# A change to a kernel

A Trainium2 kernel in Tile for eight cores. Each change is traced through the code before it is run; then its result is given, and at the end why.

## The inputs

From the reference program:

~~~python
D_MODEL = 1024
BATCH = 1
SEQ = 256
DEPTH = 2
CHUNK = 64
WINDOW = 128
WIN_CHUNKS = WINDOW // CHUNK
WIN_KEYS = WIN_CHUNKS * CHUNK
ATTN_WIDTH = D_MODEL // 2
POOL_WIDTH = D_MODEL - ATTN_WIDTH
HEAD_DIM = 64
N_Q_HEADS = ATTN_WIDTH // HEAD_DIM
N_KV_HEADS = 2
Q_PER_KV = N_Q_HEADS // N_KV_HEADS
KV_WIDTH = N_KV_HEADS * HEAD_DIM
POOL_WINDOWS = (2, 4, 8, 16)
N_POOL_GROUPS = len(POOL_WINDOWS)
POOL_GROUP_WIDTH = POOL_WIDTH // N_POOL_GROUPS
IN_WIDTH = ATTN_WIDTH + 2 * KV_WIDTH + POOL_WIDTH
D_FF = 2816
N_EXPERTS = 8
TOP_K = 2
N_DENSE = (DEPTH + 1) // 2
N_MOE = DEPTH // 2
RMS_EPS = 1e-6
kernel_name = "hybrid_swa_sink_pool_moe_sandwich"
_drawn_inputs = setup_float32
def setup_float32(seed: int = 0) -> dict:
    key = jax.random.key(0)
    ks = jax.random.split(key, 20)
    f = jnp.float32
    def nrm(k, shape, fan_in):
        return jax.random.normal(k, shape, f) * (fan_in ** -0.5)
    def gain(k, shape):
        return 1.0 + 0.1 * jax.random.normal(k, shape, f)
    return {
        "x": jax.random.normal(ks[0], (BATCH, SEQ, D_MODEL), f),
        "pre_mix_gain": gain(ks[1], (DEPTH, D_MODEL)),
        "w_in": nrm(ks[2], (DEPTH, D_MODEL, IN_WIDTH), D_MODEL),
        "attn_sinks": jax.random.normal(ks[3], (DEPTH, N_Q_HEADS), f),
        "pool_w": nrm(ks[4], (DEPTH, N_POOL_GROUPS, POOL_GROUP_WIDTH, POOL_GROUP_WIDTH), POOL_GROUP_WIDTH),
        "pool_scale": gain(ks[5], (DEPTH, POOL_WIDTH)),
        "attn_out_gain": gain(ks[6], (DEPTH, ATTN_WIDTH)),
        "pool_out_gain": gain(ks[7], (DEPTH, POOL_WIDTH)),
        "w_out": nrm(ks[8], (DEPTH, D_MODEL, D_MODEL), D_MODEL),
        "post_mix_gain": gain(ks[9], (DEPTH, D_MODEL)),
        "pre_ffn_gain": gain(ks[10], (DEPTH, D_MODEL)),
        "post_ffn_gain": gain(ks[11], (DEPTH, D_MODEL)),
        "dense_w_gate": nrm(ks[12], (N_DENSE, D_MODEL, D_FF), D_MODEL),
        "dense_w_up": nrm(ks[13], (N_DENSE, D_MODEL, D_FF), D_MODEL),
        "dense_w_down": nrm(ks[14], (N_DENSE, D_FF, D_MODEL), D_FF),
        "moe_router": nrm(ks[15], (N_MOE, D_MODEL, N_EXPERTS), D_MODEL),
        "moe_w_gate": nrm(ks[16], (N_MOE, N_EXPERTS, D_MODEL, D_FF), D_MODEL),
        "moe_w_up": nrm(ks[17], (N_MOE, N_EXPERTS, D_MODEL, D_FF), D_MODEL),
        "moe_w_down": nrm(ks[18], (N_MOE, N_EXPERTS, D_FF, D_MODEL), D_FF),
    }
def setup_float32(seed=0):
    import zlib
    import numpy as np
    out = dict(_drawn_inputs(seed))
    spreads = {}
    factors = {}
    for name, (base, spread) in spreads.items():
        noise = np.random.default_rng([zlib.crc32(name.encode()), seed]).standard_normal(out[name].shape)
        drawn = base * np.exp(spread * noise) if base else spread * noise
        out[name] = __import__('jax').numpy.asarray(drawn.astype(out[name].dtype))
    for name, factor in factors.items():
        out[name] = (out[name] * factor).astype(out[name].dtype)
    return out
def setup_inputs():
    return {k: jnp.asarray(v).astype(jnp.bfloat16) for k, v in setup_float32(0).items()}
~~~

## The kernel

This version passes the check below.

~~~python
import ml_dtypes
import numpy as np
from concourse import bass, mybir
BF = mybir.dt.bfloat16
F16 = mybir.dt.float16
F32 = mybir.dt.float32
ACT = mybir.ActivationFunctionType
ALU = mybir.AluOpType
AX = mybir.AxisListType
C8 = ("core_a", "core_b", "hbm")
G8 = [list(range(8))]
EPS = 1e-6
CAP = 128
FF = 2816
ASC = 2.0**-6
def input_shard_spec():
    return {
        "pool_w": (None, ("core_a", "core_b"), None, "hbm"),
        "pool_scale": (None, C8),
        "attn_sinks": (None, C8),
        "dense_w_gate": (None, None, C8),
        "dense_w_up": (None, None, C8),
        "dense_w_down": (None, C8, None),
        "moe_w_gate": (None, C8, None, None),
        "moe_w_up": (None, C8, None, None),
        "moe_w_down": (None, C8, None, None),
    }
def _tables():
    p = np.arange(128)
    bias = np.zeros((8, 128, 384), np.float32)
    for h in range(8):
        slope = 2.0 ** -(h + 1)
        for a, off in ((0, 0), (1, 128)):
            nk = 128 if a == 0 else 256
            t = a * 128 + p[:, None]
            s = np.arange(nk)[None, :]
            n = t // 64
            ok = (s // 64 == n) | (s // 64 == n - 1)
            bias[h, :, off : off + nk] = np.where(ok, -slope * np.abs(t - s), -1e30)
    pt = np.zeros((8, 128, 384), np.float32)
    for c in range(8):
        w = (2, 4, 8, 16)[c // 2]
        t = np.arange(256)
        cnt = np.minimum(t + 1, w)
        m = ((t[None, :] - t[:, None] >= 0) & (t[None, :] - t[:, None] < w)) / cnt[None, :]
        m = m - np.eye(256)
        pt[c, :, 0:256] = m[0:128, :]
        pt[c, :, 256:384] = m[128:256, 128:256]
    c16 = np.zeros((128, 128 + 64), np.float32)
    c16[:, 0:128] = np.eye(128)
    for a in range(2):
        for i in range(16):
            c16[p % 16 == i, 128 + a * 32 + a * 16 + i] = 1.0 / ASC
    cb = np.zeros((128, 384), np.float32)
    cb[:, 0:128] = (p[:, None] // 64) == (p[None, :] // 64)
    cb[:, 128:256] = p[:, None] < p[None, :]
    cb[:, 256:384] = 1.0
    c32 = np.zeros((128, 128 + CAP), np.float32)
    c32[:, 0:128] = (p[:, None] % 32) == (p[None, :] % 32)
    c32[:, 128:] = np.arange(CAP)[None, :]
    return (
        bias.astype(ml_dtypes.bfloat16),
        pt.astype(np.float16),
        c16.astype(np.float16),
        cb.astype(ml_dtypes.bfloat16),
        c32,
    )
def kernel(tc, ins, outs):
    nc = tc.nc
    out = outs[0]
    tb_bias, tb_pt, tb_16, tb_b, tb_32 = [nc.inline_tensor(t, name=f"tab{i}") for i, t in enumerate(_tables())]
    pid = nc.sync.partition_id()
    with tc.sbuf_pool(name="sb", bufs=1) as sb, tc.psum_pool(name="ps", bufs=1) as ps:
        def bank(k, name, dt=F32, cols=512):
            return ps.tile([128, cols], dt, name=name, tag=f"b{k}")
        nc.scalar.preload_act_table_set("natural_log_exp_and_others")
        epst = sb.tile([128, 1], F32, name="epst")
        nc.vector.memset(epst[:], EPS)
        x0 = sb.tile([128, 2, 1024], BF, name="x0", tag="big", bufs=5)
        xsrc = ins["x"][0].rearrange("(a p) d -> p a d", p=128)
        nc.sync.dma_start(out=x0[:, 0], in_=xsrc[:, 0])
        nc.scalar.dma_start(out=x0[:, 1], in_=xsrc[:, 1])
        c16 = sb.tile([128, 192], F16, name="c16")
        nc.scalar.dma_start(out=c16[:], in_=tb_16[:, :])
        ident = c16[:, 0:128]
        gp = sb.tile([128, 8], F32, name="gp")
        with nc.allow_non_contiguous_dma(reason="small"):
            nc.gpsimd.dma_start(out=gp[:], in_=ins["pre_mix_gain"][0].rearrange("(k p) -> p k", p=128))
        def load_win(l):
            w = sb.tile([128, 8, 320], BF, name=f"win{l}", tag="win", bufs=2)
            src = ins["w_in"][l].rearrange("(k p) f -> p k f", p=128)
            nc.sync.dma_start(out=w[:, :, 0:64], in_=src[:, :, bass.ds(pid * 64, 64)])
            nc.sync.dma_start(out=w[:, :, 64:128], in_=src[:, :, bass.ds((pid // 4) * 64 + 512, 64)])
            nc.sync.dma_start(out=w[:, :, 128:192], in_=src[:, :, bass.ds((pid // 4) * 64 + 640, 64)])
            nc.sync.dma_start(out=w[:, :, 192:320], in_=src[:, :, bass.ds((pid // 2) * 128 + 768, 128)])
            return w
        def load_wout(l):
            w = sb.tile([128, 8, 1024], BF, name=f"wout{l}", tag="wout")
            nc.sync.dma_start(out=w[0:64], in_=ins["w_out"][l, 0:512].rearrange("(r p) f -> p r f", p=64))
            nc.sync.dma_start(out=w[64:128], in_=ins["w_out"][l, 512:1024].rearrange("(r p) f -> p r f", p=64))
            return w
        win = [load_win(0)]
        c32 = sb.tile([128, 128 + CAP], F32, name="c32")
        nc.scalar.dma_start(out=c32[:], in_=tb_32[:, :])
        cb = sb.tile([128, 384], BF, name="cb")
        nc.scalar.dma_start(out=cb[:], in_=tb_b[:, :])
        bias = sb.tile([128, 384], BF, name="bias")
        nc.sync.dma_start(out=bias[:], in_=tb_bias[bass.ds(pid, 1)].rearrange("o p f -> p (o f)"))
        pt = sb.tile([128, 384], F16, name="pt")
        nc.sync.dma_start(out=pt[:], in_=tb_pt[bass.ds(pid, 1)].rearrange("o p f -> p (o f)"))
        poolw = sb.tile([128, 2, 64], BF, name="poolw")
        psc = sb.tile([128, 2], F32, name="psc")
        snk = sb.tile([128, 2], F32, name="snk")
        yg = sb.tile([128, 2, 8], F32, name="yg")
        with nc.allow_non_contiguous_dma(reason="small"):
            nc.scalar.dma_start(out=poolw[:], in_=ins["pool_w"].rearrange("l o p f -> p l (o f)"))
            nc.gpsimd.dma_start(out=snk[:], in_=ins["attn_sinks"].rearrange("l o -> o l").broadcast_to([128, 2]))
            nc.gpsimd.dma_start(out=psc[64:128], in_=ins["pool_scale"].rearrange("l p -> p l"))
            for l in range(2):
                nc.gpsimd.dma_start(out=yg[0:64, l], in_=ins["attn_out_gain"][l].rearrange("(r p) -> p r", p=64))
                nc.gpsimd.dma_start(out=yg[64:128, l], in_=ins["pool_out_gain"][l].rearrange("(r p) -> p r", p=64))
        wout = [load_wout(0)]
        xo_b = sb.tile([128, 256], BF, name="xo_b")
        for j in range(4):
            nc.sync.dma_start(
                out=xo_b[j * 32 : (j + 1) * 32, :], in_=ins["x"][0, bass.ds(pid * 32, 32), j * 256 : (j + 1) * 256]
            )
        gL = {}
        def load_gain(key, l):
            g = sb.tile([128, 256], BF, name=f"g_{key}{l}")
            for j in range(4):
                nc.scalar.dma_start(
                    out=g[j * 32 : (j + 1) * 32, :],
                    in_=ins[key][l : l + 1, j * 256 : (j + 1) * 256].broadcast_to([32, 256]),
                )
            gL[key, l] = g
        load_gain("post_mix_gain", 0)
        load_gain("pre_ffn_gain", 0)
        load_gain("post_ffn_gain", 0)
        dg = sb.tile([128, 8, 352], BF, name="dg", tag="dgu", bufs=2)
        nc.sync.dma_start(out=dg[:], in_=ins["dense_w_gate"][0].rearrange("(k p) f -> p k f", p=128))
        du = sb.tile([128, 8, 352], BF, name="du", tag="dgu", bufs=2)
        nc.sync.dma_start(out=du[:], in_=ins["dense_w_up"][0].rearrange("(k p) f -> p k f", p=128))
        dd = sb.tile([128, 3, 1024], BF, name="dd", tag="dd")
        nc.sync.dma_start(out=dd[:, 0:2], in_=ins["dense_w_down"][0, 0:256].rearrange("(k p) f -> p k f", p=128))
        nc.sync.dma_start(out=dd[0:96, 2], in_=ins["dense_w_down"][0, 256:352])
        load_gain("pre_mix_gain", 1)
        win.append(load_win(1))
        wout.append(load_wout(1))
        load_gain("post_mix_gain", 1)
        load_gain("pre_ffn_gain", 1)
        load_gain("post_ffn_gain", 1)
        wr = sb.tile([128, 8, 8], BF, name="wr")
        with nc.allow_non_contiguous_dma(reason="small"):
            nc.scalar.dma_start(out=wr[:], in_=ins["moe_router"][0].rearrange("(k p) e -> p k e", p=128))
        CH = [(0, 6), (6, 12), (12, 17), (17, 22)]
        wg = [sb.tile([128, 8, (e - b) * 128], BF, name=f"wg{b}") for b, e in CH]
        wu = [sb.tile([128, 8, (e - b) * 128], BF, name=f"wu{b}") for b, e in CH]
        WD = [(0, 3, "wdp", 1), (3, 2, "dgu", 2), (5, 2, "dgu", 2), (7, 3, "dd", 1), (10, 2, "win", 2), (12, 2, "win", 2), (14, 8, "wout", 1)]
        sg = ins["moe_w_gate"][0, 0].rearrange("(k p) f -> p k f", p=128)
        su = ins["moe_w_up"][0, 0].rearrange("(k p) f -> p k f", p=128)
        sd = ins["moe_w_down"][0, 0].rearrange("(k p) f -> p k f", p=128)
        for c, (b, e) in enumerate(CH):
            f = slice(b * 128, e * 128)
            nc.sync.dma_start(out=wg[c][:, 0:4], in_=sg[:, 0:4, f])
            nc.sync.dma_start(out=wg[c][:, 4:8], in_=sg[:, 4:8, f])
            nc.sync.dma_start(out=wu[c][:, 0:4], in_=su[:, 0:4, f])
            nc.sync.dma_start(out=wu[c][:, 4:8], in_=su[:, 4:8, f])
        wd = {}
        for b, n, tag, nb in WD:
            w = sb.tile([128, n, 1024], BF, name=f"wd{b}", tag=tag, bufs=nb)
            for i in range(n):
                wd[b + i] = w[:, i]
            for i in range(0, n, 2):
                e = min(n, i + 2)
                nc.sync.dma_start(out=w[:, i:e], in_=sd[:, b + i : b + e])
        n_id = [0]
        def t(shape, dt, tag):
            n_id[0] += 1
            return sb.tile(shape, dt, name=f"{tag}_{n_id[0]}", tag=tag)
        def bcast(dst, src, tag, **kw):
            with tc.collective(replica_groups=G8, shared_outs=[dst], sems=1) as cc:
                (r,) = cc.sems
                inc = cc.remote_dma_broadcast_einops(dst, src, remote_sem=r, **kw)
                cc.wait_inc(r, inc, acquire=[dst])
        def inv_sqrt(src, scale, shape, tag):
            ln = t(shape, F32, tag + "_ln")
            nc.scalar.activation(ln[:], src, ACT.Ln, scale=scale, bias=epst[:])
            r = t(shape, F32, tag)
            nc.scalar.activation(r[:], ln[:], ACT.Exp, scale=-0.5)
            return r
        def row_rstd(src):
            sq = t([128, 256], BF, "junk")
            ss = t([128, 1], F32, "ss")
            nc.scalar.activation(sq[:], src, ACT.Square, accum_out=ss[:])
            pss = bank(7, f"pss{n_id[0]}")
            nc.tensor.matmul(pss[:, 0:1], lhsT=c32[:, 0:128], rhs=ss[:], start=True, stop=True)
            return inv_sqrt(pss[:, 0:1], 1.0 / 1024, [128, 1], "rstd")
        def add_normed(x_old, f, key, l, odt=F32):
            r = row_rstd(f)
            rg = t([128, 256], F32, "rg")
            nc.vector.scalar_tensor_tensor(rg[:], f, r[:, 0:1], gL[key, l][:], op0=ALU.mult, op1=ALU.mult)
            xn = t([128, 256], odt, f"x{key}{l}")
            nc.vector.tensor_tensor(xn[:], rg[:], x_old, op=ALU.add)
            return xn
        def normed_h(x, key, l):
            r = row_rstd(x[:])
            h = t([128, 256], F16, f"h{key}{l}")
            nc.vector.scalar_tensor_tensor(h[:], x[:], r[:, 0:1], gL[key, l][:], op0=ALU.mult, op1=ALU.mult)
            return h
        def own_T(h, tag):
            pT = bank(6, f"pT{tag}", F16, 256)
            for c2 in range(2):
                nc.tensor.transpose(pT[:, c2 * 128 : (c2 + 1) * 128], h[:, c2 * 128 : (c2 + 1) * 128], ident)
            hT = t([128, 256], F16, f"hTo{tag}")
            nc.vector.tensor_copy(hT[:], pT[:, 0:256])
            return hT
        def gather_T(hT, tag):
            hA = sb.tile([128, 8, 256], F16, name=f"hA{tag}", tag="big", bufs=5)
            bcast(hA[:], hT[:], tag, repeat="R p f -> S p R f")
            return hA
        def mix(l, rhs, proj_vu, x_old):
            w = win[l]
            pqk = bank(0, f"pqk{l}")
            for k in range(8):
                nc.tensor.matmul(pqk[:, 0:256], lhsT=w[:, k, 0:128], rhs=rhs(k), start=(k == 0), stop=(k == 7))
            pvu = bank(1, f"pvu{l}")
            proj_vu(pvu, w)
            qT = t([64, 256], F16, f"qT{l}")
            kT = t([64, 256], F16, f"kT{l}")
            nc.scalar.activation(qT[:], pqk[0:64, 0:256], ACT.Copy, scale=0.125)
            nc.vector.tensor_copy(kT[:], pqk[64:128, 0:256])
            vu = t([128, 2, 192], F16, f"vu{l}")
            nc.scalar.copy(vu[:, 0], pvu[:, 0:192])
            nc.vector.tensor_copy(vu[:, 1], pvu[:, 192:384])
            ppool = bank(6, f"ppool{l}")
            nc.tensor.matmul(ppool[:, 0:256], lhsT=vu[:, 0, 64:192], rhs=pt[:, 0:256], start=True, stop=False)
            nc.tensor.matmul(ppool[:, 128:256], lhsT=vu[:, 1, 64:192], rhs=pt[:, 256:384], start=False, stop=True)
            y = t([128, 8, 32], F16, f"y{l}")
            prob = []
            for a in range(2):
                nk = 128 * (a + 1)
                s = bank(2 + a, f"s{l}{a}")
                nc.tensor.matmul(s[:, 0:nk], lhsT=ident, rhs=bias[:, a * 128 : a * 128 + nk], start=True, stop=False)
                nc.tensor.matmul(s[:, 0:nk], lhsT=qT[:, a * 128 : (a + 1) * 128], rhs=kT[:, 0:nk], start=False, stop=True)
                m = t([128, 1], F32, f"m{a}")
                nc.vector.reduce_max(m[:], s[:, 0:nk], axis=AX.X)
                nm = t([128, 1], F32, f"nm{a}")
                nc.vector.tensor_scalar(nm[:], m[:], snk[:, l : l + 1], -1.0, op0=ALU.max, op1=ALU.mult)
                e = t([128, 256], F16, f"e{a}")
                sm = t([128, 1], F32, f"sm{a}")
                nc.scalar.activation(e[:, 0:nk], s[:, 0:nk], ACT.Exp, bias=nm[:], accum_out=sm[:])
                es = t([128, 1], F32, f"es{a}")
                nc.scalar.activation(es[:], snk[:, l : l + 1], ACT.Exp, bias=nm[:])
                den = t([128, 1], F32, f"den{a}")
                nc.vector.tensor_tensor(den[:], sm[:], es[:], op=ALU.add)
                ri = t([128, 1], F32, f"ri{a}")
                nc.vector.reciprocal(ri[:], den[:])
                pr = t([128, 256], F16, f"pr{a}")
                nc.vector.tensor_scalar(pr[:, 0:nk], e[:, 0:nk], ri[:, 0:1], None, op0=ALU.mult)
                prob.append(pr)
            pooled = t([128, 256], F16, f"pooled{l}")
            nc.scalar.copy(pooled[:], ppool[:, 0:256])
            pyp = bank(5, f"pyp{l}")
            nc.tensor.matmul(pyp[64:128, 0:256], lhsT=poolw[:, l, :], rhs=pooled[:], start=True, stop=True)
            yv = y[:].rearrange("p s t -> p (s t)")
            nc.vector.tensor_scalar(yv[64:128], pyp[64:128, 0:256], psc[64:128, l : l + 1], None, op0=ALU.mult)
            ppT = bank(4, f"ppT{l}", F16, 384)
            nc.tensor.transpose(ppT[:, 0:128], prob[0][:, 0:128], ident)
            for b in range(2):
                nc.tensor.transpose(ppT[:, 128 + b * 128 : 256 + b * 128], prob[1][:, b * 128 : (b + 1) * 128], ident)
            pT = t([128, 384], F16, f"pT{l}")
            nc.vector.tensor_copy(pT[:, 0:128], ppT[:, 0:128])
            nc.scalar.copy(pT[:, 128:384], ppT[:, 128:384])
            pya = bank(0, f"pya{l}")
            nc.tensor.matmul(pya[0:64, 0:128], lhsT=vu[:, 0, 0:64], rhs=pT[:, 0:128], start=True, stop=True)
            for b in range(2):
                nc.tensor.matmul(
                    pya[0:64, 128:256], lhsT=vu[:, b, 0:64], rhs=pT[:, 128 + b * 128 : 256 + b * 128], start=(b == 0), stop=(b == 1)
                )
            nc.vector.tensor_copy(yv[0:64], pya[0:64, 0:256])
            yr = t([128, 8, 32], F16, f"yr{l}")
            bcast(yr[:], y[:], f"y{l}", rearrange="R p S f -> S p R f")
            sq = t([128, 8, 32], BF, "ysq")
            nc.scalar.activation(sq[:], yr[:], ACT.Square)
            pss = bank(7, f"pyss{l}")
            for r in range(8):
                nc.tensor.matmul(pss[:, 0:32], lhsT=cb[:, 0:128], rhs=sq[:, r, :], start=(r == 0), stop=(r == 7))
            ygd = t([128, 8, 32], F32, "ygd")
            nc.vector.tensor_tensor(ygd[:], yr[:], yg[:, l, :].unsqueeze(2).broadcast_to([128, 8, 32]), op=ALU.mult)
            rs = inv_sqrt(pss[:, 0:32], 1.0 / 512, [128, 32], "yrs")
            yn = t([128, 8, 32], F16, "yn")
            nc.vector.tensor_tensor(yn[:], ygd[:], rs[:].unsqueeze(1).broadcast_to([128, 8, 32]), op=ALU.mult)
            po = bank(1, f"po{l}")
            for r in range(8):
                for j in range(4):
                    nc.tensor.matmul(
                        po[j * 32 : (j + 1) * 32, 0:256],
                        lhsT=yn[:, r, :],
                        rhs=wout[l][:, r, j * 256 : (j + 1) * 256],
                        start=(r == 0),
                        stop=(r == 7),
                        tile_position=(0, j * 32),
                    )
            return add_normed(x_old, po[:, 0:256], "post_mix_gain", l)
        def scatter_sum(part, tag):
            rv = sb.tile([128, 2, 1024], F16, name=f"rv{tag}", tag="big", bufs=5)
            bcast(rv[:], part[:], f"rv{tag}", rearrange="R (S i) a f -> S (R i) a f")
            pf = bank(2, f"pf{tag}")
            for a in range(2):
                for j in range(4):
                    nc.tensor.matmul(
                        pf[j * 32 : (j + 1) * 32, 0:256],
                        lhsT=c16[:, 128 + a * 32 : 160 + a * 32],
                        rhs=rv[:, a, j * 256 : (j + 1) * 256],
                        start=(a == 0),
                        stop=(a == 1),
                        tile_position=(0, j * 32),
                    )
            return pf[:, 0:256]
        ss0 = sb.tile([128, 2], F32, name="ss0")
        h0 = sb.tile([128, 2, 1024], F16, name="h0", tag="big", bufs=5)
        hT0 = sb.tile([128, 8, 256], F16, name="hT0", tag="big", bufs=5)
        nc.scalar.activation(h0[:, 0], x0[:, 0], ACT.Square, accum_out=ss0[:, 0:1])
        nc.vector.scalar_tensor_tensor(
            h0[:, 1], x0[:, 1], 1.0, x0[:, 1], op0=ALU.mult, op1=ALU.mult, accum_out=ss0[:, 1:2]
        )
        rs0 = inv_sqrt(ss0[:], 1.0 / 1024, [128, 2], "rs0")
        hh0 = sb.tile([128, 2, 1024], F16, name="hh0", tag="big", bufs=5)
        for a in range(2):
            nc.vector.tensor_scalar(hh0[:, a], x0[:, a], rs0[:, a : a + 1], None, op0=ALU.mult)
        pt0 = [bank(a, f"pt0{a}", F16, 1024) for a in range(2)]
        for a in range(2):
            for k in range(8):
                nc.tensor.transpose(pt0[a][:, k * 128 : (k + 1) * 128], hh0[:, a, k * 128 : (k + 1) * 128], ident)
                if k % 2:
                    nc.vector.tensor_scalar(
                        hT0[:, k, a * 128 : (a + 1) * 128], pt0[a][:, k * 128 : (k + 1) * 128], gp[:, k : k + 1], None, op0=ALU.mult
                    )
                else:
                    nc.scalar.activation(
                        hT0[:, k, a * 128 : (a + 1) * 128], pt0[a][:, k * 128 : (k + 1) * 128], ACT.Copy, scale=gp[:, k : k + 1]
                    )
        def proj_vu0(pvu, w):
            for a in range(2):
                for k in range(8):
                    nc.tensor.matmul(
                        pvu[:, a * 192 : (a + 1) * 192],
                        lhsT=hT0[:, k, a * 128 : (a + 1) * 128],
                        rhs=w[:, k, 128:320],
                        start=(k == 0),
                        stop=(k == 7),
                    )
        x1 = mix(0, lambda k: hT0[:, k, :], proj_vu0, xo_b[:])
        hF = gather_T(own_T(normed_h(x1, "pre_ffn_gain", 0), "f0"), "f0")
        def nat(hA, k):
            j, c2 = k // 2, k % 2
            return hA[:, :, c2 * 128 + j * 32 : c2 * 128 + (j + 1) * 32]
        nc.scalar.preload_act_table_set("silu_and_others")
        actT = sb.tile([128, 3, 256], F16, name="dact")
        for m in range(3):
            n = 128 if m < 2 else 96
            pgu = bank(3 + m, f"pgu{m}")
            for wi, ww in enumerate((dg, du)):
                for k in range(8):
                    nc.tensor.matmul(
                        pgu[0:n, wi * 256 : (wi + 1) * 256],
                        lhsT=ww[:, k, m * 128 : m * 128 + n],
                        rhs=nat(hF, k),
                        start=(k == 0),
                        stop=(k == 7),
                    )
            th = t([128, 256], F32, "th")
            nc.scalar.activation(th[0:n], pgu[0:n, 0:256], ACT.Silu)
            for a in range(2):
                nc.vector.scalar_tensor_tensor(
                    actT[0:n, m, a * 128 : (a + 1) * 128].rearrange("p (r i) -> p r i", r=8),
                    th[0:n].rearrange("p (r b i) -> p b r i", r=8, b=2)[:, a],
                    ASC,
                    pgu[0:n, 256:512].rearrange("p (r b i) -> p b r i", r=8, b=2)[:, a],
                    op0=ALU.mult,
                    op1=ALU.mult,
                )
        nc.scalar.preload_act_table_set("natural_log_exp_and_others")
        part0 = sb.tile([128, 2, 1024], F16, name="part0", tag="big", bufs=5)
        for a in range(2):
            for hf in range(2):
                pd = bank((0, 1, 6, 7)[a * 2 + hf], f"pd{a}{hf}")
                for m in range(3):
                    n = 128 if m < 2 else 96
                    nc.tensor.matmul(
                        pd[:],
                        lhsT=actT[0:n, m, a * 128 : (a + 1) * 128],
                        rhs=dd[0:n, m, hf * 512 : (hf + 1) * 512],
                        start=(m == 0),
                        stop=(m == 2),
                    )
                if hf:
                    nc.scalar.copy(part0[:, a, hf * 512 : (hf + 1) * 512], pd[:])
                else:
                    nc.vector.tensor_copy(part0[:, a, hf * 512 : (hf + 1) * 512], pd[:])
        x2 = add_normed(x1[:], scatter_sum(part0, "0"), "post_ffn_gain", 0)
        hM = gather_T(own_T(normed_h(x2, "pre_mix_gain", 1), "m1"), "m1")
        def proj_vu1(pvu, w):
            for a in range(2):
                for k in range(8):
                    o = (k % 2) * 128 + (k // 2) * 32
                    for r in range(4):
                        nc.tensor.matmul(
                            pvu[r * 32 : (r + 1) * 32, a * 192 : (a + 1) * 192],
                            lhsT=hM[:, a * 4 + r, o : o + 32],
                            rhs=w[:, k, 128:320],
                            start=(k == 0),
                            stop=(k == 7),
                            tile_position=(0, r * 32),
                        )
        x3 = mix(1, lambda k: nat(hM, k), proj_vu1, x2[:])
        h = normed_h(x3, "pre_ffn_gain", 1)
        hTo = own_T(h, "e")
        hall = sb.tile([128, 2, 1024], F16, name="hall", tag="big", bufs=5)
        with tc.collective(replica_groups=G8, shared_outs=[hall[:]], sems=1) as cc:
            (r,) = cc.sems
            inc = 0
            for j in range(4):
                inc += cc.remote_dma_broadcast_einops(
                    hall[:, :, j * 256 : (j + 1) * 256],
                    h[j * 32 : (j + 1) * 32, :],
                    remote_sem=r,
                    repeat="R (a i) c -> S (R i) a c",
                    sizes={"a": 2},
                )
            cc.wait_inc(r, inc, acquire=[hall[:]])
        pl = bank(7, "pl")
        for k in range(8):
            j, c2 = k // 2, k % 2
            o = c2 * 128 + j * 32
            nc.tensor.matmul(pl[0:32, 0:8], lhsT=hTo[:, o : o + 32], rhs=wr[:, k, :], start=(k == 0), stop=(k == 7))
        lg = sb.tile([32, 8], F32, name="lg")
        nc.vector.tensor_copy(lg[:], pl[0:32, 0:8])
        mx = sb.tile([32, 8], F32, name="mx")
        nc.vector.max(mx[:], lg[:])
        nmx = sb.tile([32, 1], F32, name="nmx")
        nc.vector.tensor_scalar(nmx[:], mx[:, 0:1], -1.0, None, op0=ALU.mult)
        ex = sb.tile([32, 8], F32, name="ex")
        nc.scalar.activation(ex[:], lg[:], ACT.Exp, bias=nmx[:])
        nc.scalar.preload_act_table_set("silu_and_others")
        gm = sb.tile([32, 8], F32, name="gm")
        dn = sb.tile([32, 1], F32, name="dn")
        nc.vector.scalar_tensor_tensor(gm[:], lg[:], mx[:, 1:2], ex[:], op0=ALU.is_ge, op1=ALU.mult, accum_out=dn[:])
        rdn = sb.tile([32, 1], F32, name="rdn")
        nc.vector.reciprocal(rdn[:], dn[:])
        gt = sb.tile([32, 8], F32, name="gt")
        nc.vector.tensor_scalar(gt[:], gm[:], rdn[:, 0:1], None, op0=ALU.mult)
        ge = sb.tile([128, 2], F32, name="ge")
        bcast(ge[:], gt[:], "ge", rearrange="R (a i) S -> S (R i) a", sizes={"a": 2})
        mk = sb.tile([128, 2], BF, name="mk")
        nc.vector.tensor_scalar(mk[:], ge[:], 0.0, None, op0=ALU.is_gt)
        ppos = bank(7, "ppos")
        nc.tensor.matmul(ppos[:, 0:2], lhsT=cb[:, 128:256], rhs=mk[:], start=True, stop=False)
        nc.tensor.matmul(ppos[:, 1:2], lhsT=cb[:, 256:384], rhs=mk[:, 0:1], start=False, stop=True)
        pos = sb.tile([128, 2], F32, name="pos")
        nc.vector.tensor_copy(pos[:], ppos[:, 0:2])
        sel = sb.tile([128, 2, CAP], F16, name="sel")
        selg = sb.tile([128, 2, CAP], F16, name="selg")
        mk32 = sb.tile([128, 2], F32, name="mk32")
        nc.vector.tensor_copy(mk32[:], mk[:])
        for a in range(2):
            nc.vector.tensor_scalar(
                sel[:, a], c32[:, 128 : 128 + CAP], pos[:, a : a + 1], mk32[:, a : a + 1], op0=ALU.is_equal, op1=ALU.mult
            )
        hg = sb.tile([128, 8, CAP], F16, name="hg")
        for b in range(2):
            pg = bank(b, f"pg{b}")
            for k in range(4):
                for a in range(2):
                    nc.tensor.matmul(
                        pg[:, k * CAP : (k + 1) * CAP],
                        lhsT=hall[:, a, (b * 4 + k) * 128 : (b * 4 + k + 1) * 128],
                        rhs=sel[:, a],
                        start=(a == 0),
                        stop=(a == 1),
                    )
            if b:
                nc.scalar.copy(hg[:, 4:8], pg[:, 0 : 4 * CAP])
            else:
                nc.vector.tensor_copy(hg[:, 0:4], pg[:, 0 : 4 * CAP])
        for a in range(2):
            nc.vector.tensor_scalar(
                selg[:, a], c32[:, 128 : 128 + CAP], pos[:, a : a + 1], ge[:, a : a + 1], op0=ALU.is_equal, op1=ALU.mult
            )
        psT = bank(7, "psT", F16, 256)
        for a in range(2):
            nc.tensor.transpose(psT[0:CAP, a * 128 : (a + 1) * 128], selg[:, a], ident)
        sT = sb.tile([128, 2, 128], F16, name="sT")
        nc.vector.tensor_copy(sT[0:CAP], psT[0:CAP, 0:256])
        act = sb.tile([128, 22, CAP], F16, name="mact")
        py = [bank(4 + hf, f"py{hf}") for hf in range(2)]
        groups = [(0, 4), (4, 4), (8, 4), (12, 4), (16, 4), (20, 2)]
        for gi, (m0, gn) in enumerate(groups):
            pgt = bank(gi % 2, f"pgt{gi}")
            put = bank(2 + gi % 2, f"put{gi}")
            for pp, ww in ((pgt, wg), (put, wu)):
                for q in range(gn):
                    m = m0 + q
                    c = next(i for i, (b, e) in enumerate(CH) if b <= m < e)
                    o = (m - CH[c][0]) * 128
                    for k in range(8):
                        nc.tensor.matmul(
                            pp[:, q * CAP : (q + 1) * CAP], lhsT=ww[c][:, k, o : o + 128], rhs=hg[:, k], start=(k == 0), stop=(k == 7)
                        )
            n = gn * CAP
            th = t([128, 4 * CAP], F32, "mth")
            nc.scalar.activation(th[:, 0:n], pgt[:, 0:n], ACT.Silu)
            nc.vector.scalar_tensor_tensor(
                act[:, m0 : m0 + gn].rearrange("p m c -> p (m c)"), th[:, 0:n], ASC, put[:, 0:n], op0=ALU.mult, op1=ALU.mult
            )
            for q in range(gn):
                m = m0 + q
                for hf in range(2):
                    nc.tensor.matmul(
                        py[hf][0:CAP, :], lhsT=act[:, m], rhs=wd[m][:, hf * 512 : (hf + 1) * 512], start=(m == 0), stop=(m == 21)
                    )
        nc.scalar.preload_act_table_set("natural_log_exp_and_others")
        ye = sb.tile([128, 1024], F16, name="ye")
        nc.vector.tensor_copy(ye[0:CAP, 0:512], py[0][0:CAP, :])
        nc.scalar.copy(ye[0:CAP, 512:1024], py[1][0:CAP, :])
        part1 = sb.tile([128, 2, 1024], F16, name="part1", tag="big", bufs=5)
        for a in range(2):
            for hf in range(2):
                pq = bank(a * 2 + hf, f"pq{a}{hf}")
                nc.tensor.matmul(pq[:], lhsT=sT[0:CAP, a], rhs=ye[0:CAP, hf * 512 : (hf + 1) * 512], start=True, stop=True)
                if hf:
                    nc.scalar.copy(part1[:, a, hf * 512 : (hf + 1) * 512], pq[:])
                else:
                    nc.vector.tensor_copy(part1[:, a, hf * 512 : (hf + 1) * 512], pq[:])
        x4 = add_normed(x3[:], scatter_sum(part1, "1"), "post_ffn_gain", 1, odt=BF)
        ob = sb.tile([128, 2, 1024], BF, name="ob", tag="big", bufs=5)
        with tc.collective(replica_groups=G8, shared_outs=[ob[:]], sems=1) as cc:
            (r,) = cc.sems
            inc = 0
            for j in range(4):
                inc += cc.remote_dma_broadcast_einops(
                    ob[:, :, j * 256 : (j + 1) * 256],
                    x4[j * 32 : (j + 1) * 32, :],
                    remote_sem=r,
                    repeat="R (a i) c -> S (R i) a c",
                    sizes={"a": 2},
                )
            cc.wait_inc(r, inc, acquire=[ob[:]])
        ov = out[0].rearrange("(r a i) d -> a r i d", r=8, a=2)
        nc.sync.dma_start(out=ov[0], in_=ob[:, 0])
        nc.scalar.dma_start(out=ov[1], in_=ob[:, 1])
~~~

## The check

Each version is built for the chip and then run in the instruction-level simulator with its race detector on. The run must end, and the outputs must be finite and agree with the reference within bounds. A version can fail by a data race, a semaphore race, a deadlock, NaN or inf, wrong values, a read of memory that it has not written, or a refusal by the build. The simulator fills memory that was never written with NaN and refuses most reads of bytes that still belong to an earlier tile. Tile gives a tile its slot at its first write; tiles of one tag take their slots in the order in which the code first writes them, while other ready work may be reordered; a deadlock over slots is found when the kernel is built.

## Change 1, to the kernel above

~~~diff
--- before.py
+++ after.py
@@ -70,12 +70,16 @@
     out = outs[0]
     tb_bias, tb_pt, tb_16, tb_b, tb_32 = [nc.inline_tensor(t, name=f"tab{i}") for i, t in enumerate(_tables())]
     pid = nc.sync.partition_id()
-    with tc.sbuf_pool(name="sb", bufs=1) as sb, tc.psum_pool(name="ps", bufs=1) as ps:
+    with tc.sbuf_pool(name="sb", bufs=1) as sb, tc.psum_pool(name="ps", bufs=1) as ps, tc.manual_schedule():
         def bank(k, name, dt=F32, cols=512):
             return ps.tile([128, cols], dt, name=name, tag=f"b{k}")
         nc.scalar.preload_act_table_set("natural_log_exp_and_others")
         epst = sb.tile([128, 1], F32, name="epst")
         nc.vector.memset(epst[:], EPS)
+        def after(dma, ins):
+            tc.add_manual_dep(
+                dma.ins, ins.ins.name, mybir.DependencyInfo(mybir.DependencyClass.Sync, mybir.DependencyReason.DATA), reason="pacing"
+            )
         x0 = sb.tile([128, 2, 1024], BF, name="x0", tag="big", bufs=5)
         xsrc = ins["x"][0].rearrange("(a p) d -> p a d", p=128)
         nc.sync.dma_start(out=x0[:, 0], in_=xsrc[:, 0])
@@ -89,91 +93,98 @@
         def load_win(l):
             w = sb.tile([128, 8, 320], BF, name=f"win{l}", tag="win", bufs=2)
             src = ins["w_in"][l].rearrange("(k p) f -> p k f", p=128)
-            nc.sync.dma_start(out=w[:, :, 0:64], in_=src[:, :, bass.ds(pid * 64, 64)])
+            d = nc.sync.dma_start(out=w[:, :, 0:64], in_=src[:, :, bass.ds(pid * 64, 64)])
             nc.sync.dma_start(out=w[:, :, 64:128], in_=src[:, :, bass.ds((pid // 4) * 64 + 512, 64)])
             nc.sync.dma_start(out=w[:, :, 128:192], in_=src[:, :, bass.ds((pid // 4) * 64 + 640, 64)])
             nc.sync.dma_start(out=w[:, :, 192:320], in_=src[:, :, bass.ds((pid // 2) * 128 + 768, 128)])
-            return w
+            win.append(w)
+            return d
         def load_wout(l):
             w = sb.tile([128, 8, 1024], BF, name=f"wout{l}", tag="wout")
-            nc.sync.dma_start(out=w[0:64], in_=ins["w_out"][l, 0:512].rearrange("(r p) f -> p r f", p=64))
-            nc.sync.dma_start(out=w[64:128], in_=ins["w_out"][l, 512:1024].rearrange("(r p) f -> p r f", p=64))
-            return w
-        win = [load_win(0)]
-        c32 = sb.tile([128, 128 + CAP], F32, name="c32")
-        nc.scalar.dma_start(out=c32[:], in_=tb_32[:, :])
-        cb = sb.tile([128, 384], BF, name="cb")
-        nc.scalar.dma_start(out=cb[:], in_=tb_b[:, :])
+            wout.append(w)
+            src = ins["w_out"][l].rearrange("(b r p) f -> b p r f", b=2, p=64)
+            return [
+                nc.sync.dma_start(out=w[b * 64 : (b + 1) * 64, q * 2 : q * 2 + 2], in_=src[b, :, q * 2 : q * 2 + 2])
+                for q in range(4)
+                for b in range(2)
+            ][0]
+        win, wout = [], []
+        load_win(0)
         bias = sb.tile([128, 384], BF, name="bias")
         nc.sync.dma_start(out=bias[:], in_=tb_bias[bass.ds(pid, 1)].rearrange("o p f -> p (o f)"))
         pt = sb.tile([128, 384], F16, name="pt")
         nc.sync.dma_start(out=pt[:], in_=tb_pt[bass.ds(pid, 1)].rearrange("o p f -> p (o f)"))
+        xo_b = sb.tile([128, 256], BF, name="xo_b")
+        nc.sync.dma_start(out=xo_b[:], in_=ins["x"][0, bass.ds(pid * 32, 32)].rearrange("t (j c) -> j t c", j=4))
+        c32 = sb.tile([128, 128 + CAP], F32, name="c32")
+        cb = sb.tile([128, 384], BF, name="cb")
         poolw = sb.tile([128, 2, 64], BF, name="poolw")
         psc = sb.tile([128, 2], F32, name="psc")
         snk = sb.tile([128, 2], F32, name="snk")
         yg = sb.tile([128, 2, 8], F32, name="yg")
+        wr = sb.tile([128, 8, 8], BF, name="wr")
+        gL = {}
         with nc.allow_non_contiguous_dma(reason="small"):
-            nc.scalar.dma_start(out=poolw[:], in_=ins["pool_w"].rearrange("l o p f -> p l (o f)"))
             nc.gpsimd.dma_start(out=snk[:], in_=ins["attn_sinks"].rearrange("l o -> o l").broadcast_to([128, 2]))
             nc.gpsimd.dma_start(out=psc[64:128], in_=ins["pool_scale"].rearrange("l p -> p l"))
+            nc.sync.dma_start(out=poolw[:], in_=ins["pool_w"].rearrange("l o p f -> p l (o f)"))
             for l in range(2):
                 nc.gpsimd.dma_start(out=yg[0:64, l], in_=ins["attn_out_gain"][l].rearrange("(r p) -> p r", p=64))
                 nc.gpsimd.dma_start(out=yg[64:128, l], in_=ins["pool_out_gain"][l].rearrange("(r p) -> p r", p=64))
-        wout = [load_wout(0)]
-        xo_b = sb.tile([128, 256], BF, name="xo_b")
-        for j in range(4):
-            nc.sync.dma_start(
-                out=xo_b[j * 32 : (j + 1) * 32, :], in_=ins["x"][0, bass.ds(pid * 32, 32), j * 256 : (j + 1) * 256]
-            )
-        gL = {}
-        def load_gain(key, l):
-            g = sb.tile([128, 256], BF, name=f"g_{key}{l}")
-            for j in range(4):
-                nc.scalar.dma_start(
-                    out=g[j * 32 : (j + 1) * 32, :],
-                    in_=ins[key][l : l + 1, j * 256 : (j + 1) * 256].broadcast_to([32, 256]),
+            nc.sync.dma_start(out=cb[:], in_=tb_b[:, :])
+            nc.sync.dma_start(out=c32[:], in_=tb_32[:, :])
+            for key, l in (
+                ("post_mix_gain", 0),
+                ("pre_ffn_gain", 0),
+                ("post_ffn_gain", 0),
+                ("pre_mix_gain", 1),
+                ("post_mix_gain", 1),
+                ("pre_ffn_gain", 1),
+                ("post_ffn_gain", 1),
+            ):
+                g = sb.tile([128, 256], BF, name=f"g_{key}{l}")
+                nc.gpsimd.dma_start(
+                    out=g[:], in_=ins[key][l].rearrange("(j c) -> j c", j=4).unsqueeze(1).broadcast_to([4, 32, 256])
                 )
-            gL[key, l] = g
-        load_gain("post_mix_gain", 0)
-        load_gain("pre_ffn_gain", 0)
-        load_gain("post_ffn_gain", 0)
+                gL[key, l] = g
+            nc.gpsimd.dma_start(out=wr[:], in_=ins["moe_router"][0].rearrange("(k p) e -> p k e", p=128))
+        load_wout(0)
         dg = sb.tile([128, 8, 352], BF, name="dg", tag="dgu", bufs=2)
-        nc.sync.dma_start(out=dg[:], in_=ins["dense_w_gate"][0].rearrange("(k p) f -> p k f", p=128))
         du = sb.tile([128, 8, 352], BF, name="du", tag="dgu", bufs=2)
-        nc.sync.dma_start(out=du[:], in_=ins["dense_w_up"][0].rearrange("(k p) f -> p k f", p=128))
         dd = sb.tile([128, 3, 1024], BF, name="dd", tag="dd")
-        nc.sync.dma_start(out=dd[:, 0:2], in_=ins["dense_w_down"][0, 0:256].rearrange("(k p) f -> p k f", p=128))
-        nc.sync.dma_start(out=dd[0:96, 2], in_=ins["dense_w_down"][0, 256:352])
-        load_gain("pre_mix_gain", 1)
-        win.append(load_win(1))
-        wout.append(load_wout(1))
-        load_gain("post_mix_gain", 1)
-        load_gain("pre_ffn_gain", 1)
-        load_gain("post_ffn_gain", 1)
-        wr = sb.tile([128, 8, 8], BF, name="wr")
-        with nc.allow_non_contiguous_dma(reason="small"):
-            nc.scalar.dma_start(out=wr[:], in_=ins["moe_router"][0].rearrange("(k p) e -> p k e", p=128))
+        def load_dense(ins_after):
+            d = nc.sync.dma_start(out=dg[:], in_=ins["dense_w_gate"][0].rearrange("(k p) f -> p k f", p=128))
+            after(d, ins_after)
+            nc.sync.dma_start(out=du[:], in_=ins["dense_w_up"][0].rearrange("(k p) f -> p k f", p=128))
+            nc.sync.dma_start(out=dd[:, 0:2], in_=ins["dense_w_down"][0, 0:256].rearrange("(k p) f -> p k f", p=128))
+            nc.sync.dma_start(out=dd[0:96, 2], in_=ins["dense_w_down"][0, 256:352])
         CH = [(0, 6), (6, 12), (12, 17), (17, 22)]
         wg = [sb.tile([128, 8, (e - b) * 128], BF, name=f"wg{b}") for b, e in CH]
         wu = [sb.tile([128, 8, (e - b) * 128], BF, name=f"wu{b}") for b, e in CH]
         WD = [(0, 3, "wdp", 1), (3, 2, "dgu", 2), (5, 2, "dgu", 2), (7, 3, "dd", 1), (10, 2, "win", 2), (12, 2, "win", 2), (14, 8, "wout", 1)]
-        sg = ins["moe_w_gate"][0, 0].rearrange("(k p) f -> p k f", p=128)
-        su = ins["moe_w_up"][0, 0].rearrange("(k p) f -> p k f", p=128)
-        sd = ins["moe_w_down"][0, 0].rearrange("(k p) f -> p k f", p=128)
-        for c, (b, e) in enumerate(CH):
-            f = slice(b * 128, e * 128)
-            nc.sync.dma_start(out=wg[c][:, 0:4], in_=sg[:, 0:4, f])
-            nc.sync.dma_start(out=wg[c][:, 4:8], in_=sg[:, 4:8, f])
-            nc.sync.dma_start(out=wu[c][:, 0:4], in_=su[:, 0:4, f])
-            nc.sync.dma_start(out=wu[c][:, 4:8], in_=su[:, 4:8, f])
         wd = {}
-        for b, n, tag, nb in WD:
-            w = sb.tile([128, n, 1024], BF, name=f"wd{b}", tag=tag, bufs=nb)
+        def moe_pieces():
+            sg = ins["moe_w_gate"][0, 0].rearrange("(k p) f -> p k f", p=128)
+            su = ins["moe_w_up"][0, 0].rearrange("(k p) f -> p k f", p=128)
+            sd = ins["moe_w_down"][0, 0].rearrange("(k p) f -> p k f", p=128)
+            for c, (b, e) in enumerate(CH):
+                f = slice(b * 128, e * 128)
+                for w, src in ((wg, sg), (wu, su)):
+                    for k in range(0, 8, 2):
+                        yield nc.sync.dma_start(out=w[c][:, k : k + 2], in_=src[:, k : k + 2, f])
+            for b, n, tag, nb in WD:
+                w = sb.tile([128, n, 1024], BF, name=f"wd{b}", tag=tag, bufs=nb)
+                for i in range(n):
+                    wd[b + i] = w[:, i]
+                for i in range(0, n, 2):
+                    e = min(n, i + 2)
+                    yield nc.sync.dma_start(out=w[:, i:e], in_=sd[:, b + i : b + e])
+        pieces = moe_pieces()
+        def prefetch(n, ins_after):
             for i in range(n):
-                wd[b + i] = w[:, i]
-            for i in range(0, n, 2):
-                e = min(n, i + 2)
-                nc.sync.dma_start(out=w[:, i:e], in_=sd[:, b + i : b + e])
+                d = next(pieces, None)
+                if d is not None and i == 0 and ins_after is not None:
+                    after(d, ins_after)
         n_id = [0]
         def t(shape, dt, tag):
             n_id[0] += 1
@@ -223,7 +234,9 @@
             w = win[l]
             pqk = bank(0, f"pqk{l}")
             for k in range(8):
-                nc.tensor.matmul(pqk[:, 0:256], lhsT=w[:, k, 0:128], rhs=rhs(k), start=(k == 0), stop=(k == 7))
+                mm = nc.tensor.matmul(pqk[:, 0:256], lhsT=w[:, k, 0:128], rhs=rhs(k), start=(k == 0), stop=(k == 7))
+                if l == 1 and k == 0:
+                    prefetch(7, mm)
             pvu = bank(1, f"pvu{l}")
             proj_vu(pvu, w)
             qT = t([64, 256], F16, f"qT{l}")
@@ -282,7 +295,11 @@
             yr = t([128, 8, 32], F16, f"yr{l}")
             bcast(yr[:], y[:], f"y{l}", rearrange="R p S f -> S p R f")
             sq = t([128, 8, 32], BF, "ysq")
-            nc.scalar.activation(sq[:], yr[:], ACT.Square)
+            ms = nc.scalar.activation(sq[:], yr[:], ACT.Square)
+            if l == 0:
+                load_dense(ms)
+            else:
+                prefetch(5, ms)
             pss = bank(7, f"pyss{l}")
             for r in range(8):
                 nc.tensor.matmul(pss[:, 0:32], lhsT=cb[:, 0:128], rhs=sq[:, r, :], start=(r == 0), stop=(r == 7))
@@ -309,7 +326,7 @@
             pf = bank(2, f"pf{tag}")
             for a in range(2):
                 for j in range(4):
-                    nc.tensor.matmul(
+                    mm = nc.tensor.matmul(
                         pf[j * 32 : (j + 1) * 32, 0:256],
                         lhsT=c16[:, 128 + a * 32 : 160 + a * 32],
                         rhs=rv[:, a, j * 256 : (j + 1) * 256],
@@ -317,6 +334,8 @@
                         stop=(a == 1),
                         tile_position=(0, j * 32),
                     )
+                    if tag == "0" and a == 0 and j == 0:
+                        prefetch(5, mm)
             return pf[:, 0:256]
         ss0 = sb.tile([128, 2], F32, name="ss0")
         h0 = sb.tile([128, 2, 1024], F16, name="h0", tag="big", bufs=5)
@@ -363,13 +382,16 @@
             pgu = bank(3 + m, f"pgu{m}")
             for wi, ww in enumerate((dg, du)):
                 for k in range(8):
-                    nc.tensor.matmul(
+                    mm = nc.tensor.matmul(
                         pgu[0:n, wi * 256 : (wi + 1) * 256],
                         lhsT=ww[:, k, m * 128 : m * 128 + n],
                         rhs=nat(hF, k),
                         start=(k == 0),
                         stop=(k == 7),
                     )
+                    if m == 0 and wi == 0 and k == 0:
+                        after(load_win(1), mm)
+                        load_wout(1)
             th = t([128, 256], F32, "th")
             nc.scalar.activation(th[0:n], pgu[0:n, 0:256], ACT.Silu)
             for a in range(2):
@@ -381,7 +403,6 @@
                     op0=ALU.mult,
                     op1=ALU.mult,
                 )
-        nc.scalar.preload_act_table_set("natural_log_exp_and_others")
         part0 = sb.tile([128, 2, 1024], F16, name="part0", tag="big", bufs=5)
         for a in range(2):
             for hf in range(2):
@@ -399,6 +420,7 @@
                     nc.scalar.copy(part0[:, a, hf * 512 : (hf + 1) * 512], pd[:])
                 else:
                     nc.vector.tensor_copy(part0[:, a, hf * 512 : (hf + 1) * 512], pd[:])
+        nc.scalar.preload_act_table_set("natural_log_exp_and_others")
         x2 = add_normed(x1[:], scatter_sum(part0, "0"), "post_ffn_gain", 0)
         hM = gather_T(own_T(normed_h(x2, "pre_mix_gain", 1), "m1"), "m1")
         def proj_vu1(pvu, w):
@@ -463,7 +485,7 @@
         sel = sb.tile([128, 2, CAP], F16, name="sel")
         selg = sb.tile([128, 2, CAP], F16, name="selg")
         mk32 = sb.tile([128, 2], F32, name="mk32")
-        nc.vector.tensor_copy(mk32[:], mk[:])
+        prefetch(100, nc.vector.tensor_copy(mk32[:], mk[:]))
         for a in range(2):
             nc.vector.tensor_scalar(
                 sel[:, a], c32[:, 128 : 128 + CAP], pos[:, a : a + 1], mk32[:, a : a + 1], op0=ALU.is_equal, op1=ALU.mult
@@ -514,13 +536,11 @@
             nc.vector.scalar_tensor_tensor(
                 act[:, m0 : m0 + gn].rearrange("p m c -> p (m c)"), th[:, 0:n], ASC, put[:, 0:n], op0=ALU.mult, op1=ALU.mult
             )
-            for q in range(gn):
-                m = m0 + q
-                for hf in range(2):
-                    nc.tensor.matmul(
-                        py[hf][0:CAP, :], lhsT=act[:, m], rhs=wd[m][:, hf * 512 : (hf + 1) * 512], start=(m == 0), stop=(m == 21)
-                    )
-        nc.scalar.preload_act_table_set("natural_log_exp_and_others")
+        for m in range(22):
+            for hf in range(2):
+                nc.tensor.matmul(
+                    py[hf][0:CAP, :], lhsT=act[:, m], rhs=wd[m][:, hf * 512 : (hf + 1) * 512], start=(m == 0), stop=(m == 21)
+                )
         ye = sb.tile([128, 1024], F16, name="ye")
         nc.vector.tensor_copy(ye[0:CAP, 0:512], py[0][0:CAP, :])
         nc.scalar.copy(ye[0:CAP, 512:1024], py[1][0:CAP, :])
@@ -533,6 +553,7 @@
                     nc.scalar.copy(part1[:, a, hf * 512 : (hf + 1) * 512], pq[:])
                 else:
                     nc.vector.tensor_copy(part1[:, a, hf * 512 : (hf + 1) * 512], pq[:])
+        nc.scalar.preload_act_table_set("natural_log_exp_and_others")
         x4 = add_normed(x3[:], scatter_sum(part1, "1"), "post_ffn_gain", 1, odt=BF)
         ob = sb.tile([128, 2, 1024], BF, name="ob", tag="big", bufs=5)
         with tc.collective(replica_groups=G8, shared_outs=[ob[:]], sems=1) as cc:
~~~

### Trace

1. Hunks in diff order.
 - `tc.manual_schedule()` joins the `with`; `after(dma, ins)` adds a Sync edge between two instructions.
 - `load_win` appends to `win` and returns its first DMA. `load_wout` becomes eight DMAs. `xo_b` becomes one DMA from a `[4,32,256]` view.
 - `c32`, `cb` and `poolw` move to the sync queue. Each of the seven gains becomes one gpsimd DMA from a `[4,32,256]` broadcast, and `wr` moves to gpsimd.
 - `load_dense`, the generator `moe_pieces` and `prefetch(n, ...)` delay the weight loads (tags `dgu`, `dd`, `win`, `wout`, `wdp`, and wg/wu).
 - Calls are placed in `mix`, `scatter_sum`, the dense loop and at `mk32`.
 - Three activation-table preload lines move. The `py` matmuls (b4, b5) leave the group loop for a loop of their own.

2. Manual schedule: can written order itself block? If a tile's first write were written before the last access of the tile whose slot it needs, the engines could wait on each other. PSUM tags each have one slot, so every bank is walked.
 - b0: `pt0` a=0, `pqk0`, `pya0`, `pd00`, `pqk1`, `pya1`, `pg0`, `pgt0/2/4`, `pq00`. `pqk` is read into `qT` and `kT` before `pya`; `pg0` is read into `hg` before `pgt0`; `pgt0` is read by Silu before `pgt2`.
 - b1: `pvu` is copied to `vu` before `po`, and `po` is read in `add_normed` before the next user.
 - b2, b3: `s` is read by the max and the Exp. `pgu0` takes b3 afterwards. `pf` is finished in `add_normed`. `put` is read by the product two groups before its reuse.
 - b4, b5: `ppT`, `pyp` and `pgu1/2` are all read before `py`, which is now written last.
 - b6: `ppool` is read by `pooled` before `own_T` writes `pT`.
 - b7: `pyss` is read by `inv_sqrt(pss[:, 0:32]...)` before `add_normed` asks for b7 again; `pl`, `ppos` and `psT` are each copied out before the next.
 Every last read is written before the next first write, so no cycle arises in PSUM.

3. The `big` tag, five slots. First writes in order: x0, h0, hh0, hT0, hF, part0, rv0, hM, hall, part1, rv1, ob. The sixth, part0, needs a free slot: x0's last reader is the `hh0` scaling and h0 is never read, so both are free. rv0 and hM find hh0 and hT0 free after mix(0). hall comes after hF's dense matmuls. part1, rv1 and ob follow part0, rv0 and hM, whose readers are all written earlier. Single-slot `t()` tags (`junk`, `rstd`, `rg`, `th`, `mth`, `ysq`) are consumed before their next use. This closes too.

4. Weight-slot reuse with `prefetch`. The piece count is 4 chunks × 2 × 4 = 32 for wg/wu, then 2+1+1+2+1+1+4 = 12 for wd, 44 in all. The calls take 5 (scatter "0"), 7 (mix 1, first k) and 5 (mix 1, `ms`), which is 17; `prefetch(100, ...)` then takes 27.
 - First trip: pieces 0–4 are wg0 k=0,2,4,6 and wu0 k=0. Piece 16, the last of the early ones, is wg2 at k=0. No wd tile is touched before `mk32`.
 - wd3 and wd5 need dg and du freed, whose last matmul is in the dense loop. wd7 needs dd, finished in `pd`. wd10 and wd12 need win0 and win1, both done by the projections of mix(1). wd14 needs wout1, done by `po1`. All precede `mk32` in written order.
 - The last piece is wd14 i=6, covering k-tiles 20 and 21, so `wd[0..21]` all exist before `wd[m]` is looked up.
 Do unread columns of wg/wu remain? k = 0,2,4,6 in pairs covers 0–7 for each chunk, and the chunks cover 22 tiles. Complete.

5. Lists and late definitions. `win[0]` comes from `load_win(0)`. `win[1]` and `wout[1]` come at m=0, wi=0, k=0 of the dense loop, ahead of mix(1). wout1 takes the single `wout` slot after wout0, last read by `po0`, already written. `load_dense(ms)` runs inside mix(0), so dg, du and dd[0:96,2] are written before the dense matmuls, which read `[0:n]` with n=96 at m=2. `dd` rows 96–127 of plane 2 stay unwritten and unread.

6. The edges. `after(d, ms)` makes a DMA wait on an instruction traced earlier, given that the edge runs from the dependent instruction to the one it needs. Could the sync queue stall something its own edge needs? `load_dense` is held by the Square, which needs only the `y0` broadcast, written earlier. `load_win(1)` is held by the first `pgu` matmul, needing dg and hF, both earlier. The `pf`, `pqk1`, `ms` and `mk32` edges likewise point backwards. Even if broadcasts are issued from the same queue, written order is a valid order for all of it. Only the first DMA of each batch carries the edge; the others on the queue need it only for pacing, since tile tracking still orders slots and reads, including a matmul's wait on its weights. No correctness rests on queue completion order, which the Trainium skill's DMA page says does not exist.

7. Rewritten DMAs. For wout, `"(b r p) f -> b p r f"` with b=2, p=64 gives r=8; row b·512 + r·64 + p lands at partition b·64+p, plane r, exactly as before. q=0..3 covers planes 0–7.
 For `xo_b`, view `[j,t,c]` in flat order puts (j,t) at partition j·32+t with columns j·256+c, matching the four old copies. The gain view `[4,1,256]` broadcast to `[4,32,256]` gives partition j·32+i the j-th chunk, matching too.
 Is a `[128,256]` destination with a `[4,32,256]` source accepted? Counts are 32768 on both sides, the SBUF side keeps its partitions in dim 0, and only the DRAM side is split. The Trainium skill's DMA page picks the engine count from a number dividing both sides' slowest sizes, so sides shaped differently are ordinary for the hardware; a builder's shape check is not printed. This remains the least certain line.

8. Engine legality. `wr`, the gains, `snk` and `yg` on gpsimd are plain DRAM-to-SBUF loads without a cast; `poolw`, `cb` and `c32` on sync keep their dtypes. `poolw`, `cb` and `c32` are written before `mix(0)` reads them.

9. Table sets. After the dense Silu the set stays `silu_and_others` while `nc.scalar.copy` fills part0, then the Ln/Exp set loads before `add_normed`. The Trainium skill's ScalarE page puts copy in every set. At the end, `ye` and part1 copies run under silu, and the preload precedes `add_normed`'s Square, Ln and Exp. Values do not change.

10. The `py` accumulation. `act` holds all 22 tiles (each group writes its own m0 range), and m=0 starts and m=21 stops each of the two banks, with no other group in b4 or b5 meanwhile. The sum order over m is unchanged.

11. Weighing. Space does not grow, as the tiles and tags are the same. No certain fault was met. The riskiest new access is the wd14 write over wout1's slot; it is closed by the count of 17 early pieces against 32, which puts it after `po1`. Residual doubt sits with the builder's acceptance of the three-dimensional sources in `xo_b` and the gains. A pass is expected.

Verdict before the run: it passes the check (chance of passing: 83 in 100).

### Result

The version passed the check.

## Why change 1 passed

A near version read memory that it had not written, or went out of bounds:

~~~text
concourse.bass_interp.WorkerFailure: Worker process crashed during simulation: 1 (exit code 1), 2 (exit code 1), 4 (exit code 1), 5 (exit code 1), 7 (exit code 1), 8 (exit code 1)
Worker 1 raised RuntimeError: Attempt to read data for sbuf tensor mk32_845 (id: 162) accessed memory that's uninitialized
(The other workers' errors are in this exception's `raised`, and on stderr.)
~~~

From that version to this one:

~~~diff
--- before.py
+++ after.py
@@ -486,9 +486,9 @@
         selg = sb.tile([128, 2, CAP], F16, name="selg")
         mk32 = sb.tile([128, 2], F32, name="mk32")
+        prefetch(100, nc.vector.tensor_copy(mk32[:], mk[:]))
         for a in range(2):
             nc.vector.tensor_scalar(
                 sel[:, a], c32[:, 128 : 128 + CAP], pos[:, a : a + 1], mk32[:, a : a + 1], op0=ALU.is_equal, op1=ALU.mult
             )
-        prefetch(100, nc.vector.tensor_copy(mk32[:], mk[:]))
         hg = sb.tile([128, 8, CAP], F16, name="hg")
         for b in range(2):
~~~

The place that the near version breaks is `mk32`. The passing line `prefetch(100, nc.vector.tensor_copy(mk32[:], mk[:]))` keeps two jobs together: the copy is the only write of `mk32`, and it is also the instruction handed to `after` for the first of the remaining 27 weight pieces. It stands ahead of the loop whose `tensor_scalar` takes `mk32[:, a : a + 1]` as a per-partition scalar into `sel`.

The near version differs only in that this line stands after the loop. Both uses are VectorE instructions, and the dependency on a tile follows the order in which the code accesses it. With the read written first there is no earlier write to wait for, so the read meets bytes that were never written. The message names that tensor: "Attempt to read data for sbuf tensor mk32_845 (id: 162) accessed memory that's uninitialized". The rule comes from the message and the code: a tile's first write must be written before its first read.

The other risk, late loads into reused slots, is closed because `prefetch(100, ...)` stands after mix(1), where the `win` and `wout` readers are written, and before the loop that reads `wd[m]`. All 44 pieces have been issued by then.

On a chip. No chip run of this version is shown, and a pass in the simulator leaves that open.

The trace in hindsight. The forecast was right, and step 4 carried most of it: 5 + 7 + 5 = 17 early pieces, 27 left, 44 in all, with every `wd` tile loaded before `wd[m]` is read. Those numbers recount correctly.

Step 4 treated `mk32` only as the place of the call; no step set its write against the read in the `sel` loop, the line the near version moves.

Step 11 gives only half the reason in "the count of 17 early pieces against 32, which puts it after `po1`": that count keeps wd tiles out of the early calls, and the place of `prefetch(100, ...)` after mix(1) puts the write after `po1`.

The pass settles the doubt of step 7 about the three-dimensional sources. Step 6 rested on a guess about the direction of `add_manual_dep`.

Step 1 miscounts in "Three activation-table preload lines move": the diff moves two, both of `natural_log_exp_and_others`.

Step 8 is false in saying that `snk` and `yg` load without a cast: the inputs are bfloat16 and both tiles are `F32`, so these loads do cast, which is legal because they are issued from gpsimd.

To carry over. When a call that paces loads wraps an existing instruction, check that the wrapped instruction still stands before the first read of what it writes, as well as where the loads fall.
